# A change to a kernel

A Trainium2 kernel in Tile for eight cores. Each change is traced through the code before it is run; then its result is given, and at the end why.

## The inputs

From the reference program:

~~~python
D_MODEL = 1024
BATCH = 1
SEQ = 256
DEPTH = 1
HEAD_DIM = 64
SWA_Q_HEADS = 8
SWA_KV_HEADS = 2
SWA_GROUP = SWA_Q_HEADS // SWA_KV_HEADS
WINDOW = 128
FOX_HEADS = 8
Q_BLOCK = 128
N_EXPERTS = 32
TOP_K = 4
D_FF = D_MODEL
SWIGLU_LIMIT = 7.0
SWIGLU_ALPHA = 1.702
EXPERT_BLOCK = 256
LN_EPS = 1e-5
DEEPNORM_ALPHA = (2.0 * DEPTH) ** 0.25
DEEPNORM_BETA = (8.0 * DEPTH) ** -0.25
SWA_Q_W = SWA_Q_HEADS * HEAD_DIM
SWA_KV_W = SWA_KV_HEADS * HEAD_DIM
FOX_W = FOX_HEADS * HEAD_DIM
IN_SPLITS = (SWA_Q_W, SWA_KV_W, SWA_KV_W, FOX_W, FOX_W, FOX_W, FOX_HEADS, D_MODEL, D_MODEL)
IN_WIDTH = sum(IN_SPLITS)
kernel_name = 'hybrid_swa_sink_fox_moe_deepnorm'
_drawn_inputs = setup_float32
def setup_float32(seed: int = 0) -> dict:
    key = jax.random.key(0)
    ks = jax.random.split(key, 20)
    beta = DEEPNORM_BETA
    def dense(k, shape, fan_in, scale=1.0):
        return jax.random.normal(k, shape, jnp.float32) * (scale * fan_in ** -0.5)
    kin = jax.random.split(ks[0], len(IN_SPLITS))
    in_scales = (1.0, 1.0, beta, 1.0, 1.0, beta, 1.0, 1.0, 1.0)
    w_in = jnp.concatenate([dense(kin[i], (DEPTH, D_MODEL, w), D_MODEL, in_scales[i]) for i, w in enumerate(IN_SPLITS)], axis=-1)
    return {
        'x': jax.random.normal(ks[1], (BATCH, SEQ, D_MODEL), jnp.float32),
        'w_in': w_in,
        'b_forget': 2.0 + 4.0 * jax.random.uniform(ks[2], (DEPTH, FOX_HEADS), jnp.float32),
        'sink': 0.5 * jax.random.normal(ks[3], (DEPTH, SWA_KV_HEADS, SWA_GROUP), jnp.float32),
        'w_proj_swa': dense(ks[4], (DEPTH, SWA_Q_W, D_MODEL), SWA_Q_W, beta),
        'w_proj_fox': dense(ks[5], (DEPTH, FOX_W, D_MODEL), FOX_W, beta),
        'w_out': dense(ks[6], (DEPTH, D_MODEL, D_MODEL), D_MODEL, beta),
        'ln1_g': 1.0 + 0.02 * jax.random.normal(ks[7], (DEPTH, D_MODEL), jnp.float32),
        'ln1_b': 0.02 * jax.random.normal(ks[8], (DEPTH, D_MODEL), jnp.float32),
        'w_router': dense(ks[9], (DEPTH, D_MODEL, N_EXPERTS), D_MODEL),
        'b_router': 0.01 * jax.random.normal(ks[10], (DEPTH, N_EXPERTS), jnp.float32),
        'w_gate_up': dense(ks[11], (DEPTH, N_EXPERTS, D_MODEL, 2 * D_FF), D_MODEL, beta),
        'b_gate_up': 0.01 * jax.random.normal(ks[12], (DEPTH, N_EXPERTS, 2 * D_FF), jnp.float32),
        'w_down': dense(ks[13], (DEPTH, N_EXPERTS, D_FF, D_MODEL), D_FF, beta),
        'b_down': 0.01 * jax.random.normal(ks[14], (DEPTH, N_EXPERTS, D_MODEL), jnp.float32),
        'ln2_g': 1.0 + 0.02 * jax.random.normal(ks[15], (DEPTH, D_MODEL), jnp.float32),
        'ln2_b': 0.02 * jax.random.normal(ks[16], (DEPTH, D_MODEL), jnp.float32),
    }
def setup_float32(seed=0):
    import zlib
    import numpy as np
    out = dict(_drawn_inputs(seed))
    spreads = {}
    factors = {'b_forget': 41.224,
     'sink': 24.195,
     'b_router': 6.54,
     'b_gate_up': 26.253,
     'b_down': 8.0,
     'ln2_g': 8.11,
     'ln2_b': 8.14}
    for name, (base, spread) in spreads.items():
        noise = np.random.default_rng([zlib.crc32(name.encode()), seed]).standard_normal(out[name].shape)
        drawn = base * np.exp(spread * noise) if base else spread * noise
        out[name] = __import__('jax').numpy.asarray(drawn.astype(out[name].dtype))
    for name, factor in factors.items():
        out[name] = (out[name] * factor).astype(out[name].dtype)
    return out
def setup_inputs():
    return {k: jnp.asarray(v).astype(jnp.bfloat16) for k, v in setup_float32(0).items()}
~~~

## The kernel

This version passes the check below.

~~~python
import numpy as np
from concourse import mybir
import concourse.bass as bass
BF = mybir.dt.bfloat16
F32 = mybir.dt.float32
I32 = mybir.dt.int32
OP = mybir.AluOpType
AF = mybir.ActivationFunctionType
AX = mybir.AxisListType
C8 = ("core_a", "core_b", "hbm")
GROUPS = [list(range(8))]
ALPHA = 2.0 ** 0.25
EPS = 1e-5
NEG = -1.0e30
CAP = 64
NCH = 25
NCH2 = 6
NA = 6
NB1 = 3
NB2 = 4
ORDER = [(0, 0), (0, 1), (1, 0), (0, 2), (1, 1), (0, 3), (1, 2), (1, 3)]
PAYW = 98
NG = 2
def input_shard_spec():
    return {
        "w_gate_up": (None, C8, None, None),
        "b_gate_up": (None, C8, None),
        "w_down": (None, C8, None, None),
        "b_down": (None, C8, None),
        "w_proj_swa": (None, None, C8),
        "w_proj_fox": (None, None, C8),
        "w_out": (None, None, C8),
    }
def _flag_table():
    t = np.zeros((8, 128, 16), np.float32)
    slopes = 2.0 ** (-np.arange(1, 9, dtype=np.float64))
    for c in range(8):
        task, qb = c // 2, c % 2
        f = 1.0 if task >= 2 else 0.0
        row = np.zeros(16, np.float32)
        row[0] = 0.125 * (qb == 0)
        row[1] = 0.125 * (qb == 1)
        row[2] = f
        row[3] = 1.0 - f
        row[4] = -f
        row[5] = 128.0 * qb
        row[6] = 128.0 if f == 0 else 1.0e9
        row[7] = NEG * f
        for j in range(4):
            row[8 + j] = -slopes[4 * task + j] if f == 0 else 0.0
        row[12] = 128.0 * c
        row[13] = 128.0 * c - 512.0
        t[c] = row[None, :]
    return t
def kernel(tc, ins, outs):
    nc = tc.nc
    V, S, T, P, Y = nc.vector, nc.scalar, nc.tensor, nc.gpsimd, nc.sync
    pid = nc.partition_id()
    u = (pid // 2) % 2
    f4 = pid // 4
    uf = pid // 6
    q_off = (pid // 2) * 256 + f4 * 256
    k_off = u * 64 + f4 * 768 + uf * 192 + 512
    v_off = u * 64 + f4 * 1152 + uf * 192 + 640
    flags_d = nc.inline_tensor(_flag_table(), name="core_flags")
    w_in = ins["w_in"][0]
    sync_dep = mybir.DependencyInfo(mybir.DependencyClass.Sync, mybir.DependencyReason.DATA)
    with (
        tc.sbuf_pool(name="wp", bufs=1) as wp,
        tc.sbuf_pool(name="cp", bufs=1) as cp,
        tc.psum_pool(name="pp", bufs=8) as pp,
    ):
        spc = tc.sbuf_pool(name="sp", bufs=1)
        G1 = cp.tile([128, 8, 256], BF, name="G1")
        G2 = cp.tile([128, 8, 256], BF, name="G2")
        G3 = cp.tile([128, 8, 2, PAYW], F32, name="G3")
        G1f = G1[:].rearrange("p r f -> p (r f)")
        rt0 = G1f[:, 0:1536].rearrange("p (t f) -> p t f", t=2)
        rt1 = G1f[:, 1536:2048].rearrange("p (t f) -> p t f", t=2)
        G5 = G2
        ccm = tc.collective(replica_groups=GROUPS, shared_outs=[G1[:], G2[:], G3[:]], sems=5 + NG)
        cc = ccm.__enter__()
        def exchange(i, dst, src, pattern="R p f -> S p R f", kind="repeat"):
            r = cc.sems[i]
            inc = cc.remote_dma_broadcast_einops(dst, src, remote_sem=r, **{kind: pattern})
            cc.wait_inc(r, inc, acquire=[dst])
        sp = spc.__enter__()
        def bank(name, dt=F32):
            n = 512 if dt == F32 else 1024
            return pp.tile([128, n], dt, name=name, tag="bank")
        flags = cp.tile([128, 16], F32, name="flags")
        xs = cp.tile([128, 2, 1024], BF, name="xs")
        xv = ins["x"][0].rearrange("(t p) d -> p t d", p=128)
        Y.dma_start(out=xs[:, 0, :], in_=xv[:, 0, :])
        S.dma_start(out=xs[:, 1, :], in_=xv[:, 1, :])
        wps = cp.tile([128, 4, 128], BF, name="wps")
        wpf = cp.tile([128, 4, 128], BF, name="wpf")
        S.dma_start(out=wps[:].rearrange("p (t i) n -> p t (i n)", i=2), in_=ins["w_proj_swa"][0].rearrange("(t p i) n -> p t (i n)", p=128, i=2))
        S.dma_start(out=wpf[:].rearrange("p (t i) n -> p t (i n)", i=2), in_=ins["w_proj_fox"][0].rearrange("(t p i) n -> p t (i n)", p=128, i=2))
        Y.dma_start(out=flags[:], in_=flags_d[bass.ds(pid, 1), :, :].rearrange("o p f -> (o p) f"))
        wkv = sp.tile([128, 8, 512], BF, name="wkv")
        wq = sp.tile([128, 8, 256], BF, name="wq")
        wf = sp.tile([128, 8, 4], BF, name="wf")
        wg = sp.tile([128, 8, 256], BF, name="wg")
        wv = w_in.rearrange("(k p) n -> p k n", p=128)
        Y.dma_start(out=wf[:], in_=wv[:, :, bass.ds(u * 4 + 2304, 4)])
        bfg = cp.tile([1, 4], BF, name="bfg")
        Y.dma_start(out=bfg[:], in_=ins["b_forget"][:, bass.ds(u * 4, 4)])
        snk = cp.tile([1, 4], BF, name="snk")
        Y.dma_start(out=snk[:], in_=ins["sink"][0, bass.ds(u, 1), :])
        for h in range(2):
            kk = slice(4 * h, 4 * h + 4)
            Y.dma_start(out=wkv[:, kk, 0:256], in_=wv[:, kk, bass.ds(k_off, 256)])
            Y.dma_start(out=wkv[:, kk, 256:512], in_=wv[:, kk, bass.ds(v_off, 256)])
        Y.dma_start(out=wq[:], in_=wv[:, :, bass.ds(q_off, 256)])
        Y.dma_start(out=wg[:, :, 0:128], in_=wv[:, :, bass.ds(pid * 128 + 2312, 128)])
        Y.dma_start(out=wg[:, :, 128:256], in_=wv[:, :, bass.ds(pid * 128 + 3336, 128)])
        wo = cp.tile([128, 8, 128], BF, name="wo")
        Y.dma_start(out=wo[:], in_=ins["w_out"][0].rearrange("(k p) n -> p k n", p=128))
        bt = cp.tile([128, 4, 128], BF, name="bt")
        bd = cp.tile([4, 1024], BF, name="bd")
        lnr = cp.tile([4, 4, 256], BF, name="lnr")
        plan = [(kind, e, k) for kind, e in ORDER for k in range(8 if kind == 0 else 4)]
        chunks = {}
        def load_chunk(i):
            kind, e, k = plan[i]
            if NCH <= i < NCH + NCH2:
                w = sp.tile([128, 2048], BF, name=f"w{i}", tag="wchunk2", bufs=NCH2)
            else:
                w = wp.tile([128, 2048], BF, name=f"w{i}", tag="wchunk", bufs=NCH)
            if kind == 0:
                d = Y.dma_start(out=w[:], in_=ins["w_gate_up"][0, e, k * 128:(k + 1) * 128, :])
            elif e == 3:
                src = ins["w_down"][0, e, :, k * 256:(k + 1) * 256].rearrange("(k p) n -> p k n", p=128)
                for h in range(2 if k == 3 else 1):
                    ks = slice(4 * h, 4 * h + 4) if k == 3 else slice(0, 8)
                    d = Y.dma_start(out=w[:].rearrange("p (k n) -> p k n", k=8)[:, ks, :], in_=src[:, ks, :])
            else:
                src = ins["w_down"][0, e, k * 256:(k + 1) * 256, :].rearrange("(i p) n -> p i n", p=128)
                d = Y.dma_start(out=w[:].rearrange("p (i n) -> p i n", i=2), in_=src)
            chunks[plan[i]] = w
            return d
        def load_chunks(n, after=None):
            for _ in range(n):
                if len(chunks) == 48:
                    return
                d = load_chunk(len(chunks))
                if after is not None:
                    tc.add_manual_dep(d.ins, after.ins.name, sync_dep, reason="leave the queues to the exchange")
        load_chunks(NA)
        wrk = cp.tile([128, 8, 32], BF, name="wrk")
        Y.dma_start(out=wrk[:], in_=ins["w_router"][0].rearrange("(p k) n -> p k n", k=8))
        gbk = cp.tile([128, 2, 8], BF, name="gbk")
        Y.dma_start(out=gbk[:, 0, :], in_=ins["ln1_g"][0].rearrange("(p k) -> p k", k=8))
        Y.dma_start(out=gbk[:, 1, :], in_=ins["ln1_b"][0].rearrange("(p k) -> p k", k=8))
        wro = cp.tile([128, 32], BF, name="wro")
        Y.dma_start(out=wro[:], in_=ins["w_router"][0, bass.ds(pid * 128, 128), :])
        gco = cp.tile([128, 1], BF, name="gco")
        Y.dma_start(out=gco[:], in_=ins["ln1_g"][0, bass.ds(pid * 128, 128)].unsqueeze(1))
        br = cp.tile([1, 32], BF, name="br")
        Y.dma_start(out=br[:], in_=ins["b_router"][:])
        gb1 = cp.tile([1, 2, 1024], BF, name="gb1")
        Y.dma_start(out=gb1[:, 0, :], in_=ins["ln1_g"][:])
        Y.dma_start(out=gb1[:, 1, :], in_=ins["ln1_b"][:])
        ALL = {mybir.EngineType.PE, mybir.EngineType.DVE, mybir.EngineType.Activation, mybir.EngineType.Pool}
        msm = tc.manual_schedule(engines=ALL)
        msm.__enter__()
        D0 = cp.tile([128, 256], F32, name="D0")
        P.iota(D0[:], pattern=[[-1, 256]], base=0, channel_multiplier=1, allow_small_or_imprecise_dtypes=True)
        ones = cp.tile([128, 128], BF, name="ones")
        V.memset(ones[:], 1.0)
        zer = cp.tile([128, 512], BF, name="zer")
        V.memset(zer[:], 0.0)
        dmy = cp.tile([128, 4], F32, name="dmy")
        V.memset(dmy[:], 1.0)
        S.activation(dmy[:, 0:1], dmy[:, 1:2], AF.Ln)
        S.activation(dmy[:, 0:1], dmy[:, 1:2], AF.Exp)
        ident = cp.tile([128, 128], BF, name="ident")
        V.tensor_scalar(ident[:], D0[:, 0:128], 0.0, None, OP.is_equal)
        triA = cp.tile([128, 256], F32, name="triA")
        V.tensor_scalar(triA[:], D0[:], 0.0, None, OP.is_le)
        jv = sp.tile([128, 4, 128], F32, name="jv")
        P.iota(jv[:], pattern=[[-1, 4], [0, 128]], base=0, channel_multiplier=1, allow_small_or_imprecise_dtypes=True)
        c3 = sp.tile([96, 256], BF, name="c3")
        P.memset(c3[:], 0.0)
        wup = bank("wup")
        for i in range(8):
            T.matmul(wup[:], ones[:], zer[:], start=True, stop=True)
        Dq = sp.tile([128, 256], F32, name="Dq")
        V.tensor_scalar(Dq[:], D0[:], flags[:, 5:6], None, OP.add)
        Mk = sp.tile([128, 256], F32, name="Mk")
        Mk2 = sp.tile([128, 256], F32, name="Mk2")
        V.tensor_scalar(Mk[:], Dq[:], 0.0, NEG, OP.is_lt, OP.mult)
        xT = sp.tile([128, 8, 256], BF, name="xT")
        for h in range(2):
            px = bank(f"px{h}", BF)
            for t in range(2):
                for kk in range(4):
                    k = 4 * h + kk
                    T.transpose(px[:, kk * 256 + t * 128: kk * 256 + (t + 1) * 128],
                                xs[:, t, k * 128:(k + 1) * 128], ident[:])
            (V.tensor_copy if h == 0 else S.copy)(out=xT[:, 4 * h:4 * h + 4, :].rearrange("p k t -> p (k t)"), in_=px[:])
        xTq = sp.tile([128, 8, 128], BF, name="xTq")
        P.tensor_copy(out=xTq[:], in_=xT[:, :, bass.ds((pid % 2) * 128, 128)])
        selK = sp.tile([128, 4, 128], BF, name="selK")
        sK2 = sp.tile([128, 4, 128], BF, name="sK2")
        pf = bank("pf")
        for t in range(2):
            for k in range(8):
                T.matmul(pf[:, t * 4:(t + 1) * 4], xT[:, k, t * 128:(t + 1) * 128], wf[:, k, :], start=(k == 0), stop=False)
            T.matmul(pf[:, t * 4:(t + 1) * 4], ones[0:1, :], bfg[:], start=False, stop=True)
        T.matmul(pf[:, 8:12], ones[0:1, :], snk[:], start=True, stop=True)
        kveff = sp.tile([128, 2, 512], BF, name="kveff")
        pk = [bank(f"pkv{t}") for t in range(2)]
        for h in range(2):
            for t in range(2):
                for k in range(4 * h, 4 * h + 4):
                    T.matmul(pk[t][:], xT[:, k, t * 128:(t + 1) * 128], wkv[:, k, :], start=(k == 0), stop=(k == 7))
        zf = sp.tile([128, 12], F32, name="zf")
        V.tensor_copy(out=zf[:], in_=pf[:, 0:12])
        az = sp.tile([128, 8], F32, name="az")
        V.scalar_tensor_tensor(out=az[:], in0=zf[:, 0:8], scalar=-1.0, in1=zf[:, 0:8], op0=OP.mult, op1=OP.min)
        S.activation(az[:], az[:], AF.Exp)
        S.activation(az[:], az[:], AF.Ln, bias=1.0)
        V.tensor_scalar(Mk2[:], Dq[:], flags[:, 6:7], NEG, OP.is_ge, OP.mult)
        V.tensor_tensor(out=Mk[:], in0=Mk[:], in1=Mk2[:], op=OP.add)
        bias = sp.tile([128, 2, 2, 256], BF, name="bias")
        for j in range(4):
            V.scalar_tensor_tensor(out=bias[:, j % 2, j // 2, :], in0=Dq[:], scalar=flags[:, 8 + j:9 + j],
                                   in1=Mk[:], op0=OP.mult, op1=OP.add)
        V.tensor_scalar(selK[:], jv[:], 0.0, None, OP.is_equal)
        for sft in (32.0, 64.0):
            V.scalar_tensor_tensor(out=selK[:], in0=jv[:], scalar=sft, in1=selK[:], op0=OP.is_equal, op1=OP.add)
        lf = sp.tile([128, 2, 4], F32, name="lf")
        lff = lf[:].rearrange("p t j -> p (t j)")
        V.scalar_tensor_tensor(out=lff, in0=zf[:, 0:8], scalar=0.0, in1=az[:], op0=OP.min, op1=OP.subtract)
        V.tensor_scalar(lff, lff, flags[:, 4:5], None, OP.mult)
        crow = bank("crow")
        T.matmul(crow[0:4, 0:256], lf[:, 0, :], triA[:], start=True, stop=False)
        T.matmul(crow[0:4, 128:256], lf[:, 1, :], triA[:, 0:128], start=False, stop=True)
        nsk = sp.tile([128, 4], F32, name="nsk")
        V.tensor_scalar(nsk[:].rearrange("p (a b) -> p a b", a=2),
                        zf[:, 8:12].rearrange("p (b a) -> p a b", a=2), flags[:, 3:4], flags[:, 7:8], OP.mult, OP.add)
        V.tensor_scalar(nsk[:], nsk[:], -1.0, None, OP.mult)
        r1 = sp.tile([4, 256], F32, name="r1")
        md = sp.tile([4, 256], BF, name="md")
        V.tensor_copy(out=c3[0:4, :], in_=crow[0:4, 0:256])
        V.tensor_tensor(out=r1[:], in0=crow[0:4, 0:256], in1=c3[0:4, :], op=OP.subtract)
        V.tensor_copy(out=md[:], in_=r1[:])
        V.tensor_copy(out=c3[32:36, :], in_=md[:])
        V.tensor_tensor(out=c3[64:68, :], in0=r1[:], in1=md[:], op=OP.subtract)
        pq = bank("pq")
        for k in range(8):
            T.matmul(pq[:, 0:256], xTq[:, k, :], wq[:, k, :], start=(k == 0), stop=(k == 7))
        ps = [bank(f"ps{par}") for par in range(2)]
        for par in range(2):
            T.matmul(ps[par][:], ident[:], bias[:, par, :, :].rearrange("p a k -> p (a k)"), start=True, stop=False,
                     skip_group_check=True)
            for pr in range(2):
                T.matmul(ps[par][:, pr * 256:(pr + 1) * 256], selK[0:96, 2 * pr + par, :], c3[:], start=False, stop=False,
                         skip_group_check=True)
        qeff = sp.tile([128, 256], BF, name="qeff")
        for t in range(2):
            tmp = sp.tile([128, 2, 4, 64], F32, name=f"kvt{t}", tag="kvt", bufs=2)
            pk4 = pk[t][:].rearrange("p (c j d) -> p c j d", c=2, j=4)
            S.activation(tmp[:], pk4[:, :, 0:1, :].to_broadcast([128, 2, 4, 64]), AF.Copy, scale=flags[:, 3:4])
            V.scalar_tensor_tensor(out=kveff[:, t, :], in0=pk[t][:], scalar=flags[:, 2:3],
                                   in1=tmp[:].rearrange("p c j d -> p (c j d)"), op0=OP.mult, op1=OP.add)
        S.activation(qeff[:], pq[:, 0:256], AF.Copy, scale=0.125)
        pt = bank("pqkT", BF)
        for t in range(2):
            for pr in range(2):
                o = 256 + pr * 256 + t * 128
                T.transpose(pt[:, o:o + 128], kveff[:, t, pr * 128:(pr + 1) * 128], ident[:])
        for pr in range(2):
            T.transpose(pt[:, pr * 128:(pr + 1) * 128], qeff[:, pr * 128:(pr + 1) * 128], ident[:])
        qkT = sp.tile([128, 768], BF, name="qkT")
        V.tensor_copy(out=qkT[:], in_=pt[:, 0:768])
        mx = sp.tile([128, 4], F32, name="mx")
        nm = sp.tile([128, 4], F32, name="nm")
        pb = sp.tile([128, 4, 256], BF, name="pb")
        rs = sp.tile([128, 4], F32, name="rs")
        es = sp.tile([128, 4], F32, name="es")
        for par in range(2):
            rows = slice(64 * par, 64 * par + 64)
            for pr in range(2):
                T.matmul(ps[par][:, pr * 256:(pr + 1) * 256], qkT[rows, pr * 128:(pr + 1) * 128],
                         qkT[rows, 256 + pr * 256:512 + pr * 256], start=False, stop=True, skip_group_check=True)
        for par in range(2):
            jj = slice(2 * par, 2 * par + 2)
            V.reduce_max(out=mx[:, jj], in_=ps[par][:].rearrange("p (a k) -> p a k", a=2), axis=AX.X)
            V.scalar_tensor_tensor(out=nm[:, jj], in0=mx[:, jj], scalar=-1.0, in1=nsk[:, jj], op0=OP.mult, op1=OP.min)
            for pr in range(2):
                j = 2 * par + pr
                S.activation(pb[:, j, :], ps[par][:, pr * 256:(pr + 1) * 256], AF.Exp, bias=nm[:, j:j + 1],
                             accum_out=rs[:, j:j + 1])
        V.tensor_tensor(out=es[:], in0=nm[:], in1=nsk[:], op=OP.subtract)
        S.activation(es[:], es[:], AF.Exp)
        pg = bank("pg")
        for g in range(2):
            for k in range(8):
                T.matmul(pg[:, g * 256:(g + 1) * 256], wg[:, k, g * 128:(g + 1) * 128], xT[:, k, :],
                         start=(k == 0), stop=(k == 7))
        PT = sp.tile([128, 8, 128], BF, name="PT")
        pTs = []
        for par in range(2):
            pT = bank(f"pT{par}", BF)
            for jj in range(2):
                for kt in range(2):
                    o = (jj * 2 + kt) * 128
                    T.transpose(pT[:, o:o + 128], pb[:, 2 * par + jj, kt * 128:(kt + 1) * 128], ident[:])
            pTs.append(pT)
            V.tensor_copy(out=PT[:, 4 * par:4 * par + 4, :].rearrange("p a q -> p (a q)"), in_=pT[:, 0:512])
        V.tensor_tensor(out=rs[:], in0=rs[:], in1=es[:], op=OP.add)
        V.reciprocal(rs[:], rs[:])
        pav = [bank(f"pav{par}") for par in range(2)]
        att = sp.tile([128, 2, 2, 64], BF, name="att")
        for par in range(2):
            for pr in range(2):
                j = 2 * pr + par
                jj = par * 2 + pr
                for kt in range(2):
                    T.matmul(pav[par][:, pr * 64:(pr + 1) * 64], PT[:, jj * 2 + kt, :],
                             kveff[:, kt, 256 + j * 64:320 + j * 64], start=(kt == 0), stop=(kt == 1))
            V.tensor_tensor(out=att[:, :, par, :], in0=pav[par][:, 0:128].rearrange("p (b d) -> p b d", b=2),
                            in1=rs[:, 2 * par:2 * par + 2].unsqueeze(2).to_broadcast([128, 2, 64]), op=OP.mult)
        paT = bank("paT", BF)
        for pr in range(2):
            T.transpose(paT[:, pr * 128:(pr + 1) * 128], att[:].rearrange("p b a (d i) -> p i (b a d)", i=2)[:, pr, :], ident[:])
        attT = sp.tile([128, 256], BF, name="attT")
        a_done = V.tensor_copy(out=attT[:], in_=paT[:, 0:256])
        exchange(0, G1[:], attT[:])
        load_chunks(NB1, a_done)
        sg = sp.tile([128, 512], F32, name="sg")
        S.activation(sg[:], pg[:], AF.Sigmoid)
        S.activation(dmy[:, 0:1], sg[:, 0:1], AF.Exp)
        gbc = sp.tile([128, 2, 8, 128], BF, name="gbc")
        P.tensor_copy(out=gbc[:], in_=gbk[:].unsqueeze(3).to_broadcast([128, 2, 8, 128]))
        gcf = cp.tile([128, 1], F32, name="gcf")
        V.tensor_copy(out=gcf[:], in_=gco[:])
        gwr = cp.tile([128, 34], F32, name="gwr")
        V.memset(gwr[:], 1.0)
        V.tensor_scalar(gwr[:, 0:32], wro[:], gcf[:, 0:1], None, OP.mult)
        xTo = sp.tile([128, 256], F32, name="xTo")
        V.tensor_scalar(xTo[:].unsqueeze(1), xT[:, bass.ds(pid, 1), :], ALPHA, None, OP.mult)
        pcol = bank("pcol")
        for i in range(2):
            for k in range(8):
                T.matmul(pcol[:, i * 8 + k:i * 8 + k + 1], gb1[:, i, k * 128:(k + 1) * 128], ones[0:1, 0:1],
                         start=True, stop=True)
        gcol = cp.tile([128, 16], F32, name="gcol")
        V.tensor_copy(out=gcol[:], in_=pcol[:, 0:16])
        py = bank("py")
        for half, w in ((0, wps), (1, wpf)):
            for t in range(2):
                for pr in range(2):
                    R = 2 * (2 * half + t)
                    T.matmul(py[:, half * 256:(half + 1) * 256], w[:, 2 * t + pr, :],
                             G1[:, R:R + 2, pr * 128:(pr + 1) * 128],
                             start=(t == 0 and pr == 0), stop=(t == 1 and pr == 1))
        mx2 = sp.tile([128, 512], F32, name="mx2")
        V.tensor_tensor(out=mx2[:], in0=py[:], in1=sg[:], op=OP.mult)
        mixT = sp.tile([128, 256], BF, name="mixT")
        m_done = V.tensor_tensor(out=mixT[:], in0=mx2[:, 0:256], in1=mx2[:, 256:512], op=OP.add)
        exchange(1, G2[:], mixT[:])
        load_chunks(NB2, m_done)
        pc12 = bank("pc12")
        for i in range(2):
            for k in range(8):
                T.matmul(pc12[:, i * 32:(i + 1) * 32], gbc[:, i, k, :], wrk[:, k, :], start=(k == 0), stop=(k == 7 and i == 0))
        T.matmul(pc12[:, 32:64], ones[0:1, :], br[:], start=False, stop=True)
        C12 = cp.tile([128, 64], F32, name="C12")
        V.tensor_copy(out=C12[:], in_=pc12[:, 0:64])
        ustr = cp.tile([128, 128], BF, name="ustr")
        V.tensor_scalar(ustr[:], D0[:, 0:128], 0.0, None, OP.is_lt)
        mhalf = cp.tile([128, 2], F32, name="mhalf")
        P.memset(mhalf[:], -0.5)
        iot = cp.tile([128, CAP], F32, name="iot")
        P.iota(iot[:], pattern=[[1, CAP]], base=0, channel_multiplier=0, allow_small_or_imprecise_dtypes=True)
        mv4 = cp.tile([128, 32, 4], F32, name="mv4")
        P.iota(mv4[:], pattern=[[-4, 32], [0, 4]], base=0, channel_multiplier=1, allow_small_or_imprecise_dtypes=True)
        tv = cp.tile([128, 136], F32, name="tv")
        P.iota(tv[:], pattern=[[-1, 136]], base=8, channel_multiplier=4, allow_small_or_imprecise_dtypes=True)
        tv2 = cp.tile([128, 136], F32, name="tv2")
        P.iota(tv2[:], pattern=[[-1, 136]], base=8, channel_multiplier=8, allow_small_or_imprecise_dtypes=True)
        qv = cp.tile([4, 32, 4], F32, name="qv")
        P.iota(qv[:], pattern=[[0, 32], [-1, 4]], base=0, channel_multiplier=1, allow_small_or_imprecise_dtypes=True)
        selv = sp.tile([128, 512], F32, name="selv")
        P.iota(selv[:], pattern=[[-1, 8], [0, 64]], base=0, channel_multiplier=1, allow_small_or_imprecise_dtypes=True)
        selG = cp.tile([128, 512], BF, name="selG")
        V.tensor_scalar(selG[:], selv[:], 0.0, None, OP.is_equal)
        selU = cp.tile([128, 512], BF, name="selU")
        V.tensor_scalar(selU[:], selv[:], 8.0, None, OP.is_equal)
        P.memset(bt[:], 0.0)
        po = bank("po")
        for k in range(8):
            T.matmul(po[:, 0:256], wo[:, k, :], G2[:, k, :], start=(k == 0), stop=(k == 7))
        rT = sp.tile([128, 256], F32, name="rT")
        V.tensor_tensor(out=rT[:], in0=po[:, 0:256], in1=xTo[:], op=OP.add)
        rTb = sp.tile([128, 256], BF, name="rTb")
        S.copy(out=rTb[:], in_=rT[:])
        rsq = sp.tile([128, 256], F32, name="rsq")
        V.tensor_tensor(out=rsq[:], in0=rT[:], in1=rT[:], op=OP.mult)
        pay = sp.tile([128, 2, PAYW], F32, name="pay")
        pst1 = bank("pst1")
        for t in range(2):
            tt = slice(t * 128, (t + 1) * 128)
            T.matmul(pst1[:, t * 34:t * 34 + 33], rT[:, tt], gwr[:, 0:33], start=True, stop=True)
        prg = bank("prg", BF)
        for t in range(2):
            T.transpose(prg[:, t * 128:(t + 1) * 128], rTb[:, t * 128:(t + 1) * 128], ident[:])
        for t in range(2):
            tt = slice(t * 128, (t + 1) * 128)
            T.matmul(pst1[:, t * 34 + 33:t * 34 + 34], rsq[:, tt], gwr[:, 33:34], start=True, stop=True)
        S.copy(out=pay[:, :, 0:64].bitcast(BF), in_=prg[:, 0:256].rearrange("p (t c) -> p t c", t=2))
        r_done = V.tensor_copy(out=pay[:, :, 64:PAYW], in_=pst1[:, 0:68].rearrange("p (t c) -> p t c", t=2))
        exchange(2, G3[:].rearrange("p r t c -> p r (t c)"), pay[:].rearrange("p t c -> p (t c)"))
        spc.__exit__(None, None, None)
        spc = tc.sbuf_pool(name="sp2", bufs=1, reuse_waits="tile")
        sp = spc.__enter__()
        d = Y.dma_start(out=bt[0:16, :, :], in_=ins["b_gate_up"][0].rearrange("e (m f) -> m e f", f=128))
        tc.add_manual_dep(d.ins, r_done.ins.name, sync_dep, reason="leave the queues to the exchange")
        Y.dma_start(out=bd[:], in_=ins["b_down"][0])
        for i, n in enumerate(("ln1_g", "ln1_b", "ln2_g", "ln2_b")):
            Y.dma_start(out=lnr[:, i, :], in_=ins[n][0].rearrange("(q f) -> q f", q=4))
        load_chunks(NCH + NCH2 - len(chunks), r_done)
        Ls = sp.tile([128, 2, 34], F32, name="Ls")
        V.reduce_sum(out=Ls[:], in_=G3[:, :, :, 64:PAYW].rearrange("p r t c -> p t c r"), axis=AX.X)
        nmean = sp.tile([128, 2], F32, name="nmean")
        V.tensor_scalar(nmean[:], Ls[:, :, 32], -1.0 / 1024, None, OP.mult)
        m2 = sp.tile([128, 2], F32, name="m2")
        V.tensor_tensor(out=m2[:], in0=nmean[:], in1=nmean[:], op=OP.mult)
        rstd = sp.tile([128, 2], F32, name="rstd")
        V.scalar_tensor_tensor(out=rstd[:], in0=Ls[:, :, 33], scalar=1.0 / 1024, in1=m2[:], op0=OP.mult, op1=OP.subtract)
        V.tensor_scalar(rstd[:], rstd[:], 0.0, EPS, OP.max, OP.add)
        P.tensor_tensor(out=rstd[:], in0=rstd[:], in1=mhalf[:], op=OP.pow)
        nmr = sp.tile([128, 2], F32, name="nmr")
        V.tensor_tensor(out=nmr[:], in0=nmean[:], in1=rstd[:], op=OP.mult)
        hn = sp.tile([128, 2, 1024], BF, name="hn")
        for t in range(2):
            S.activation(hn[:, t, :].rearrange("p (r c) -> p r c", r=8), G3[:, :, t, 0:64].bitcast(BF), AF.Identity,
                         bias=nmr[:, t:t + 1], scale=rstd[:, t:t + 1])
        lg = sp.tile([128, 2, 32], F32, name="lg")
        t8 = sp.tile([128, 2, 8], F32, name="t8")
        m4b = sp.tile([128, 2, 4], BF, name="m4b")
        for t in range(2):
            V.scalar_tensor_tensor(out=lg[:, t, :], in0=C12[:, 0:32], scalar=nmr[:, t:t + 1], in1=C12[:, 32:64],
                                   op0=OP.mult, op1=OP.add)
        for t in range(2):
            V.scalar_tensor_tensor(out=lg[:, t, :], in0=Ls[:, t, 0:32], scalar=rstd[:, t:t + 1], in1=lg[:, t, :],
                                   op0=OP.mult, op1=OP.add)
        for t in range(2):
            V.max(out=t8[:, t, :], in_=lg[:, t, :])
        for t in range(2):
            V.tensor_scalar(m4b[:, t, :], lg[:, t, bass.ds(pid * 4, 4)], t8[:, t, 3:4], None, OP.is_ge)
        pc = bank("pc")
        T.matmul(pc[:, 0:4], ustr[:], m4b[:, 0, :], start=True, stop=True)
        T.matmul(pc[:, 4:8], ones[:], m4b[:, 0, :], start=True, stop=False)
        T.matmul(pc[:, 4:8], ustr[:], m4b[:, 1, :], start=False, stop=True)
        ps4 = sp.tile([128, 2, 4], F32, name="ps4")
        m4f = sp.tile([128, 8], F32, name="m4f")
        V.tensor_scalar(m4f[:], m4b[:].rearrange("p t e -> p (t e)"), -1.0e4, 1.0e4, OP.mult, OP.add)
        V.tensor_tensor(out=ps4[:].rearrange("p t e -> p (t e)"), in0=pc[:, 0:8], in1=m4f[:], op=OP.add)
        oh = sp.tile([128, 2, 4, CAP], BF, name="oh")
        for t in range(2):
            V.tensor_tensor(out=oh[:, t, :, :], in0=iot[:].unsqueeze(1).to_broadcast([128, 4, CAP]),
                            in1=ps4[:, t, :].unsqueeze(2).to_broadcast([128, 4, CAP]), op=OP.is_equal)
        xe = sp.tile([128, 8, 256], BF, name="xe")
        for h in range(4):
            pe = bank(f"pe{h}")
            for kk in range(2):
                k = 2 * h + kk
                for t in range(2):
                    T.matmul(pe[:, kk * 256:(kk + 1) * 256], hn[:, t, k * 128:(k + 1) * 128],
                             oh[:, t, :, :].rearrange("p e s -> p (e s)"), start=(t == 0), stop=(t == 1))
                if kk == 0:
                    V.tensor_scalar(xe[:, k, :], pe[:, 0:256], gcol[:, k:k + 1], gcol[:, 8 + k:9 + k], OP.mult, OP.add)
                else:
                    S.activation(xe[:, k, :], pe[:, 256:512], AF.Identity, bias=gcol[:, 8 + k:9 + k], scale=gcol[:, k:k + 1])
        msm.__exit__(None, None, None)
        nt = sp.tile([128, 2], F32, name="nt")
        gt = sp.tile([128, 2, 32], F32, name="gt")
        den = sp.tile([128, 2], F32, name="den")
        V.tensor_scalar(nt[:], t8[:, :, 0], -1.0, None, OP.mult)
        for t in range(2):
            S.activation(gt[:, t, :], lg[:, t, :], AF.Exp, bias=nt[:, t:t + 1])
        S.activation(dmy[:, 2:3], gt[:, 1, 0:1], AF.Sigmoid)
        for t in range(2):
            V.scalar_tensor_tensor(out=gt[:, t, :], in0=lg[:, t, :], scalar=t8[:, t, 3:4], in1=gt[:, t, :],
                                   op0=OP.is_ge, op1=OP.mult)
        V.reduce_sum(out=den[:], in_=gt[:], axis=AX.X)
        V.reciprocal(den[:], den[:])
        g4b = sp.tile([128, 2, 4], BF, name="g4b")
        V.tensor_tensor(out=g4b[:], in0=gt[:, :, bass.ds(pid * 4, 4)], in1=den[:].unsqueeze(2).to_broadcast([128, 2, 4]), op=OP.mult)
        ohg = sp.tile([128, 2, 4, CAP], BF, name="ohg")
        V.tensor_tensor(out=ohg[:].rearrange("p t e s -> p (t e) s"), in0=oh[:].rearrange("p t e s -> p (t e) s"),
                        in1=g4b[:].rearrange("p t e -> p (t e)").unsqueeze(2).to_broadcast([128, 8, CAP]), op=OP.mult)
        blk = cp.tile([128, 128], F32, name="blk")
        mv4f = mv4[:].rearrange("p m q -> p (m q)")
        V.tensor_scalar(blk[:], mv4f, 0.0, 0.25, OP.is_ge, OP.mult)
        V.scalar_tensor_tensor(out=blk[:], in0=mv4f, scalar=3.5, in1=blk[:], op0=OP.is_lt, op1=OP.mult)
        own = cp.tile([128, 2, 136], BF, name="own")
        for t in range(2):
            V.tensor_scalar(own[:, t, :], tv[:], flags[:, 12 + t:13 + t], None, OP.is_equal)
        sums = cp.tile([128, 136], BF, name="sums")
        V.tensor_scalar(sums[:], tv2[:], 0.0, None, OP.is_equal)
        for r in range(1, 9):
            V.scalar_tensor_tensor(out=sums[:], in0=tv2[:], scalar=128.0 * r, in1=sums[:], op0=OP.is_equal, op1=OP.add)
        part0 = sp.tile([128, 2, 768], BF, name="part0")
        part1 = sp.tile([128, 2, 256], BF, name="part1")
        ats, sgs = {}, {}
        ysb = [sp.tile([128, 1024], BF, name=f"ysb{p}") for p in range(2)]
        acc = []
        def gate_up(e):
            ga = bank(f"ga{e}")
            ua = bank(f"ua{e}")
            T.matmul(ga[:], bt[:, e, :], selG[:], start=True, stop=False, skip_group_check=True)
            T.matmul(ua[:], bt[:, e, :], selU[:], start=True, stop=False, skip_group_check=True)
            for k in range(8):
                w = chunks[0, e, k]
                for m in range(16):
                    dst = ga if m < 8 else ua
                    mm = m % 8
                    T.matmul(dst[:, mm * 64:(mm + 1) * 64], w[:, m * 128:(m + 1) * 128], xe[:, k, e * 64:(e + 1) * 64],
                             start=False, stop=(k == 7), skip_group_check=True)
            us = sp.tile([128, 512], F32, name=f"us{e}", tag="us", bufs=1)
            S.copy(out=us[:], in_=ua[:])
            gs = sp.tile([128, 512], F32, name=f"gs{e}", tag="gs", bufs=1)
            V.tensor_scalar(gs[:], ga[:], 7.0, None, OP.min)
            sgm = sp.tile([128, 512], F32, name=f"sgm{e}", tag="sgm", bufs=1)
            S.activation(sgm[:], gs[:], AF.Sigmoid, scale=1.702)
            V.tensor_scalar(us[:], us[:], 7.0, -7.0, OP.min, OP.max)
            V.scalar_tensor_tensor(out=us[:], in0=us[:], scalar=1.0, in1=gs[:], op0=OP.add, op1=OP.mult)
            at = sp.tile([128, 512], BF, name=f"at{e}", tag="at", bufs=2)
            V.tensor_tensor(out=at[:], in0=us[:], in1=sgm[:], op=OP.mult)
            ats[e], sgs[e] = at, sgm
        def down(e):
            off = (e % 2) * 64
            ys, at = ysb[e // 2], ats[e]
            if e < 3:
                yp = [bank(f"y{e}_{n}") for n in range(2)]
                for c in range(4):
                    w = chunks[1, e, c]
                    for i in range(2):
                        k = 2 * c + i
                        for n in range(2):
                            T.matmul(yp[n][off:off + 64, :], at[:, k * 64:(k + 1) * 64],
                                     w[:, i * 1024 + n * 512:i * 1024 + (n + 1) * 512], start=(k == 0), stop=(k == 7))
                V.tensor_copy(out=ys[off:off + 64, 0:512], in_=yp[0][off:off + 64, :])
                S.copy(out=ys[off:off + 64, 512:1024], in_=yp[1][off:off + 64, :])
                if e == 1:
                    for t in range(2):
                        for n in range(2):
                            T.matmul(acc[t][n][:], cw[:, 0, :].rearrange("s (p t) -> s t p", t=2)[:, t, :], ys[:, n * 512:(n + 1) * 512],
                                     start=False, stop=False, skip_group_check=True)
                return
            for c in range(5):
                if c < 4:
                    w = chunks[1, e, c]
                    yq = bank(f"y3_{c}")
                    for k in range(8):
                        T.matmul(yq[64:128, 0:256], at[:, k * 64:(k + 1) * 64], w[:, k * 256:(k + 1) * 256],
                                 start=(k == 0), stop=(k == 7))
                    S.copy(out=ys[64:128, c * 256:(c + 1) * 256], in_=yq[64:128, 0:256])
                if c > 0:
                    b = c - 1
                    n, h = divmod(b, 2)
                    cs = slice(h * 256, (h + 1) * 256)
                    for t in range(2):
                        T.matmul(acc[t][n][:, cs], cw[:, 1, :].rearrange("s (p t) -> s t p", t=2)[:, t, :],
                                 ys[:, b * 256:(b + 1) * 256], start=False, stop=True, skip_group_check=True)
                    for t in range(2):
                        dst = part0[:, t, b * 256:(b + 1) * 256] if b < 3 else part1[:, t, :]
                        (V.tensor_copy if t == 0 or b < 3 else S.copy)(out=dst, in_=acc[t][n][:, cs])
                    if b == 2:
                        exchange(3, rt0, part0[:], "R (S p) t f -> S (R p) t f", "rearrange")
        gate_up(0)
        pcb = bank("pcb", BF)
        for pr in range(2):
            for t in range(2):
                o = pr * 256 + t * 128
                T.transpose(pcb[:, o:o + 128], ohg[:, t, 2 * pr:2 * pr + 2, :].rearrange("p e s -> p (e s)"), ident[:])
        for t in range(2):
            T.transpose(pcb[0:4, 512 + t * 128:640 + t * 128], g4b[:, t, :], ident[:])
        cw = sp.tile([128, 2, 256], BF, name="cw")
        V.tensor_copy(out=cw[:].rearrange("p a t -> p (a t)"), in_=pcb[:, 0:512])
        g4T = cp.tile([4, 256], BF, name="g4T")
        V.tensor_copy(out=g4T[:], in_=pcb[0:4, 512:768])
        selQ = sp.tile([4, 32, 4], BF, name="selQ")
        V.tensor_scalar(selQ[:], qv[:], 0.0, None, OP.is_equal)
        lnq = sp.tile([128, 4, 256], F32, name="lnq")
        for i in range(2):
            plq = bank(f"plq{i}")
            T.matmul(plq[:], selQ[:].rearrange("p m q -> p (m q)"), lnr[:, 2 * i:2 * i + 2, :], start=True, stop=True)
            S.copy(out=lnq[:, 2 * i:2 * i + 2, :].rearrange("p i f -> p (i f)"), in_=plq[:])
        pres = bank("pres")
        for q in range(4):
            for t in range(2):
                T.matmul(pres[:, 0:256], own[:, t, 8 - q:136 - q], hn[:, t, q * 256:(q + 1) * 256],
                         start=(q == 0 and t == 0), stop=(q == 3 and t == 1))
        rsf = sp.tile([128, 256], F32, name="rsf")
        V.scalar_tensor_tensor(out=rsf[:], in0=pres[:, 0:256], scalar=ALPHA, in1=lnq[:, 0, :], op0=OP.mult, op1=OP.mult)
        res = sp.tile([128, 256], BF, name="res")
        V.scalar_tensor_tensor(out=res[:], in0=lnq[:, 1, :], scalar=ALPHA, in1=rsf[:], op0=OP.mult, op1=OP.add)
        acc += [[bank(f"acc{t}{n}") for n in range(2)] for t in range(2)]
        for t in range(2):
            for n in range(2):
                T.matmul(acc[t][n][:], g4T[:].rearrange("e (p t) -> e t p", t=2)[:, t, :], bd[:, n * 512:(n + 1) * 512], start=True, stop=False,
                         skip_group_check=True)
        load_chunks(48 - len(chunks))
        epsc = cp.tile([128, 1], F32, name="epsc")
        P.memset(epsc[:], EPS)
        fin = None
        for kind, e in ORDER[1:]:
            if (kind, e) == (1, 3):
                msm = tc.manual_schedule(engines={mybir.EngineType.PE, mybir.EngineType.DVE, mybir.EngineType.Activation})
                msm.__enter__()
            (gate_up if kind == 0 else down)(e)
            if (kind, e) == (0, 3):
                S.activation(dmy[:, 3:4], sgs[3][:, 0:1], AF.Sqrt)
        exchange(4, rt1, part1[:], "R (S p) t f -> S (R p) t f", "rearrange")
        fin = bank("fin")
        T.matmul(fin[:, 0:256], ident[:], res[:], start=True, stop=False)
        for q in range(4):
            for t in range(2):
                r = rt0[:, t, q * 256:(q + 1) * 256] if q < 3 else rt1[:, t, :]
                o = 8 - 4 * t - q
                T.matmul(fin[:, 0:256], sums[:, o:o + 128], r, start=False, stop=(q == 3 and t == 1))
        st2 = sp.tile([128, 6], F32, name="st2")
        V.bn_stats(out=st2[:], in_=fin[:, 0:256])
        mv2 = sp.tile([128, 2], F32, name="mv2")
        V.bn_aggr(out=mv2[:], in_=st2[:])
        V.scalar_tensor_tensor(out=mv2[:, 1:2], in0=mv2[:, 0:1], scalar=mv2[:, 0:1], in1=mv2[:, 1:2], op0=OP.mult, op1=OP.add)
        pst = bank("pst")
        T.matmul(pst[:, 0:2], blk[:], mv2[:], start=True, stop=True)
        ms = sp.tile([128, 2], F32, name="ms")
        V.tensor_copy(out=ms[:], in_=pst[:, 0:2])
        vr = sp.tile([128, 1], F32, name="vr")
        V.scalar_tensor_tensor(out=vr[:], in0=ms[:, 0:1], scalar=ms[:, 0:1], in1=ms[:, 1:2], op0=OP.mult, op1=OP.subtract)
        V.tensor_scalar(vr[:], vr[:], 0.0, None, OP.min)
        S.activation(vr[:], vr[:], AF.Sqrt, bias=epsc[:], scale=-1.0)
        yn = sp.tile([128, 256], F32, name="yn")
        V.scalar_tensor_tensor(out=yn[:], in0=fin[:, 0:256], scalar=ms[:, 0:1], in1=lnq[:, 2, :], op0=OP.subtract, op1=OP.mult)
        V.reciprocal(vr[:], vr[:])
        yo = sp.tile([128, 256], BF, name="yo")
        V.scalar_tensor_tensor(out=yo[:], in0=yn[:], scalar=vr[:], in1=lnq[:, 3, :], op0=OP.mult, op1=OP.add)
        msm.__exit__(None, None, None)
        ov = outs[0][0].rearrange("(r m) (q f) -> (m q) r f", r=8, q=4)
        for h in range(NG):
            hs = slice(h * 128 // NG, (h + 1) * 128 // NG)
            exchange(5 + h, G5[hs, :, :], yo[hs, :])
        for h in range(NG):
            hs = slice(h * 128 // NG, (h + 1) * 128 // NG)
            (Y if h % 2 == 0 else S).dma_start(out=ov[hs, :, :], in_=G5[hs, :, :])
        ccm.__exit__(None, None, None)
        spc.__exit__(None, None, None)
~~~

## The check

Each version is built for the chip and then run in the instruction-level simulator with its race detector on. The run must end, and the outputs must be finite and agree with the reference within bounds. A version can fail by a data race, a semaphore race, a deadlock, NaN or inf, wrong values, a read of memory that it has not written, or a refusal by the build. The simulator fills memory that was never written with NaN and refuses most reads of bytes that still belong to an earlier tile. Tile gives a tile its slot at its first write; tiles of one tag take their slots in the order in which the code first writes them, while other ready work may be reordered; a deadlock over slots is found when the kernel is built. The race detector takes semaphore waits and drains, with what follows from them, as order. Queue order serves between TensorE's matmuls and transposes, except in the row-tile case below; on another engine it does not order a compute instruction's write after an earlier compute instruction's read, whatever the distance. It also counts as data races, when nothing orders them, two engines on one PSUM bank and 32-partition quadrant, reads included; two matmuls from different row tiles of one tiling mode into one bank and quadrant; and two Pool instructions in which different Q7 cores both read or both write the same 16 partitions, the cores being counted from each operand's start partition. A wait on an engine's compute instruction covers its earlier compute instructions. Most reads of SBUF or PSUM bytes last written under another tensor's name are refused, padding included.

## Change 1, to the kernel above

~~~diff
--- before.py
+++ after.py
@@ -20,7 +20,8 @@
 NB2 = 4
 ORDER = [(0, 0), (0, 1), (1, 0), (0, 2), (1, 1), (0, 3), (1, 2), (1, 3)]
 PAYW = 98
-NG = 2
+NG = 4
+PIECES = [(0, 2), (2, 3), (3, 4)]
 def input_shard_spec():
     return {
         "w_gate_up": (None, C8, None, None),
@@ -75,10 +76,9 @@
         G2 = cp.tile([128, 8, 256], BF, name="G2")
         G3 = cp.tile([128, 8, 2, PAYW], F32, name="G3")
         G1f = G1[:].rearrange("p r f -> p (r f)")
-        rt0 = G1f[:, 0:1536].rearrange("p (t f) -> p t f", t=2)
-        rt1 = G1f[:, 1536:2048].rearrange("p (t f) -> p t f", t=2)
+        rts = [G1f[:, a * 512:b * 512].rearrange("p (t f) -> p t f", t=2) for a, b in PIECES]
         G5 = G2
-        ccm = tc.collective(replica_groups=GROUPS, shared_outs=[G1[:], G2[:], G3[:]], sems=5 + NG)
+        ccm = tc.collective(replica_groups=GROUPS, shared_outs=[G1[:], G2[:], G3[:]], sems=3 + len(PIECES) + NG)
         cc = ccm.__enter__()
         def exchange(i, dst, src, pattern="R p f -> S p R f", kind="repeat"):
             r = cc.sems[i]
@@ -497,7 +497,7 @@
                         in1=g4b[:].rearrange("p t e -> p (t e)").unsqueeze(2).to_broadcast([128, 8, CAP]), op=OP.mult)
         blk = cp.tile([128, 128], F32, name="blk")
         mv4f = mv4[:].rearrange("p m q -> p (m q)")
-        V.tensor_scalar(blk[:], mv4f, 0.0, 0.25, OP.is_ge, OP.mult)
+        V.tensor_scalar(blk[:], mv4f, 0.0, 1.0 / 1024, OP.is_ge, OP.mult)
         V.scalar_tensor_tensor(out=blk[:], in0=mv4f, scalar=3.5, in1=blk[:], op0=OP.is_lt, op1=OP.mult)
         own = cp.tile([128, 2, 136], BF, name="own")
         for t in range(2):
@@ -506,8 +506,7 @@
         V.tensor_scalar(sums[:], tv2[:], 0.0, None, OP.is_equal)
         for r in range(1, 9):
             V.scalar_tensor_tensor(out=sums[:], in0=tv2[:], scalar=128.0 * r, in1=sums[:], op0=OP.is_equal, op1=OP.add)
-        part0 = sp.tile([128, 2, 768], BF, name="part0")
-        part1 = sp.tile([128, 2, 256], BF, name="part1")
+        parts = [sp.tile([128, 2, (b - a) * 256], BF, name=f"part{i}") for i, (a, b) in enumerate(PIECES)]
         ats, sgs = {}, {}
         ysb = [sp.tile([128, 1024], BF, name=f"ysb{p}") for p in range(2)]
         acc = []
@@ -549,31 +548,32 @@
                 V.tensor_copy(out=ys[off:off + 64, 0:512], in_=yp[0][off:off + 64, :])
                 S.copy(out=ys[off:off + 64, 512:1024], in_=yp[1][off:off + 64, :])
                 if e == 1:
-                    for t in range(2):
-                        for n in range(2):
-                            T.matmul(acc[t][n][:], cw[:, 0, :].rearrange("s (p t) -> s t p", t=2)[:, t, :], ys[:, n * 512:(n + 1) * 512],
-                                     start=False, stop=False, skip_group_check=True)
+                    for q in range(4):
+                        combine(q, 0)
                 return
-            for c in range(5):
-                if c < 4:
-                    w = chunks[1, e, c]
-                    yq = bank(f"y3_{c}")
-                    for k in range(8):
-                        T.matmul(yq[64:128, 0:256], at[:, k * 64:(k + 1) * 64], w[:, k * 256:(k + 1) * 256],
-                                 start=(k == 0), stop=(k == 7))
-                    S.copy(out=ys[64:128, c * 256:(c + 1) * 256], in_=yq[64:128, 0:256])
-                if c > 0:
-                    b = c - 1
-                    n, h = divmod(b, 2)
-                    cs = slice(h * 256, (h + 1) * 256)
-                    for t in range(2):
-                        T.matmul(acc[t][n][:, cs], cw[:, 1, :].rearrange("s (p t) -> s t p", t=2)[:, t, :],
-                                 ys[:, b * 256:(b + 1) * 256], start=False, stop=True, skip_group_check=True)
-                    for t in range(2):
-                        dst = part0[:, t, b * 256:(b + 1) * 256] if b < 3 else part1[:, t, :]
-                        (V.tensor_copy if t == 0 or b < 3 else S.copy)(out=dst, in_=acc[t][n][:, cs])
-                    if b == 2:
-                        exchange(3, rt0, part0[:], "R (S p) t f -> S (R p) t f", "rearrange")
+            for c in range(4):
+                w = chunks[1, e, c]
+                yq = bank(f"y3_{c}")
+                for k in range(8):
+                    if c > 0 and k == 4:
+                        finish(c - 1)
+                    T.matmul(yq[64:128, 0:256], at[:, k * 64:(k + 1) * 64], w[:, k * 256:(k + 1) * 256],
+                             start=(k == 0), stop=(k == 7))
+                S.copy(out=ys[64:128, c * 256:(c + 1) * 256], in_=yq[64:128, 0:256])
+            finish(3)
+        def combine(q, pair):
+            for t in range(2):
+                T.matmul(acc[q][:, t * 256:(t + 1) * 256], cw[:, pair, :].rearrange("s (p t) -> s t p", t=2)[:, t, :],
+                         ysb[pair][:, q * 256:(q + 1) * 256], start=False, stop=(pair == 1), skip_group_check=True)
+        def finish(q):
+            combine(q, 1)
+            i = [q < b for a, b in PIECES].index(True)
+            a, b = PIECES[i]
+            for t in range(2):
+                (V.tensor_copy if t == 0 else S.copy)(out=parts[i][:, t, (q - a) * 256:(q - a + 1) * 256],
+                                                      in_=acc[q][:, t * 256:(t + 1) * 256])
+            if q == b - 1:
+                exchange(3 + i, rts[i], parts[i][:], "R (S p) t f -> S (R p) t f", "rearrange")
         gate_up(0)
         pcb = bank("pcb", BF)
         for pr in range(2):
@@ -602,11 +602,11 @@
         V.scalar_tensor_tensor(out=rsf[:], in0=pres[:, 0:256], scalar=ALPHA, in1=lnq[:, 0, :], op0=OP.mult, op1=OP.mult)
         res = sp.tile([128, 256], BF, name="res")
         V.scalar_tensor_tensor(out=res[:], in0=lnq[:, 1, :], scalar=ALPHA, in1=rsf[:], op0=OP.mult, op1=OP.add)
-        acc += [[bank(f"acc{t}{n}") for n in range(2)] for t in range(2)]
-        for t in range(2):
-            for n in range(2):
-                T.matmul(acc[t][n][:], g4T[:].rearrange("e (p t) -> e t p", t=2)[:, t, :], bd[:, n * 512:(n + 1) * 512], start=True, stop=False,
-                         skip_group_check=True)
+        acc += [bank(f"acc{q}") for q in range(4)]
+        for q in range(4):
+            for t in range(2):
+                T.matmul(acc[q][:, t * 256:(t + 1) * 256], g4T[:].rearrange("e (p t) -> e t p", t=2)[:, t, :],
+                         bd[:, q * 256:(q + 1) * 256], start=True, stop=False, skip_group_check=True)
         load_chunks(48 - len(chunks))
         epsc = cp.tile([128, 1], F32, name="epsc")
         P.memset(epsc[:], EPS)
@@ -618,23 +618,22 @@
             (gate_up if kind == 0 else down)(e)
             if (kind, e) == (0, 3):
                 S.activation(dmy[:, 3:4], sgs[3][:, 0:1], AF.Sqrt)
-        exchange(4, rt1, part1[:], "R (S p) t f -> S (R p) t f", "rearrange")
         fin = bank("fin")
         T.matmul(fin[:, 0:256], ident[:], res[:], start=True, stop=False)
         for q in range(4):
             for t in range(2):
-                r = rt0[:, t, q * 256:(q + 1) * 256] if q < 3 else rt1[:, t, :]
+                i = [q < b for a, b in PIECES].index(True)
+                c = q - PIECES[i][0]
+                r = rts[i][:, t, c * 256:(c + 1) * 256]
                 o = 8 - 4 * t - q
                 T.matmul(fin[:, 0:256], sums[:, o:o + 128], r, start=False, stop=(q == 3 and t == 1))
-        st2 = sp.tile([128, 6], F32, name="st2")
-        V.bn_stats(out=st2[:], in_=fin[:, 0:256])
         mv2 = sp.tile([128, 2], F32, name="mv2")
-        V.bn_aggr(out=mv2[:], in_=st2[:])
-        V.scalar_tensor_tensor(out=mv2[:, 1:2], in0=mv2[:, 0:1], scalar=mv2[:, 0:1], in1=mv2[:, 1:2], op0=OP.mult, op1=OP.add)
+        xsq = sp.tile([128, 256], F32, name="xsq")
+        S.activation(xsq[:], fin[:, 0:256], AF.Square, accum_out=mv2[:, 1:2])
+        V.reduce_sum(out=mv2[:, 0:1], in_=fin[:, 0:256], axis=AX.X)
         pst = bank("pst")
         T.matmul(pst[:, 0:2], blk[:], mv2[:], start=True, stop=True)
-        ms = sp.tile([128, 2], F32, name="ms")
-        V.tensor_copy(out=ms[:], in_=pst[:, 0:2])
+        ms = pst
         vr = sp.tile([128, 1], F32, name="vr")
         V.scalar_tensor_tensor(out=vr[:], in0=ms[:, 0:1], scalar=ms[:, 0:1], in1=ms[:, 1:2], op0=OP.mult, op1=OP.subtract)
         V.tensor_scalar(vr[:], vr[:], 0.0, None, OP.min)
@@ -648,7 +647,7 @@
         ov = outs[0][0].rearrange("(r m) (q f) -> (m q) r f", r=8, q=4)
         for h in range(NG):
             hs = slice(h * 128 // NG, (h + 1) * 128 // NG)
-            exchange(5 + h, G5[hs, :, :], yo[hs, :])
+            exchange(3 + len(PIECES) + h, G5[hs, :, :], yo[hs, :])
         for h in range(NG):
             hs = slice(h * 128 // NG, (h + 1) * 128 // NG)
             (Y if h % 2 == 0 else S).dma_start(out=ov[hs, :, :], in_=G5[hs, :, :])
~~~

### Trace

1. The diff, hunk by hunk.
 - `NG` goes from 2 to 4, and `PIECES = [(0, 2), (2, 3), (3, 4)]` is new.
 - `rt0`/`rt1` become `rts`, three views of G1. The semaphore count is `3 + len(PIECES) + NG`.
 - `blk` is scaled by 1/1024 where it was 0.25.
 - `part0`/`part1` become `parts`.
 - `down` is rewritten: expert 1 calls `combine(q, 0)`, expert 3 calls `finish` inside its k loop. `combine` and `finish` are new.
 - `acc` is indexed by column quarter q, with both t halves in one PSUM bank. It is opened by eight matmuls, where four stood.
 - The exchange after the loop is gone. The `fin` reads use `rts`.
 - `bn_stats`/`bn_aggr` are replaced by a ScalarE Square with `accum_out` and a VectorE `reduce_sum`.
 - `ms = pst` replaces an SBUF copy.
 - The final exchanges start at semaphore 6.

2. Semaphores. The count is 3 + 3 + 4 = 10. Used are 0, 1, 2; `3 + i` for i = 0, 1, 2, giving 3, 4, 5; then `3 + len(PIECES) + h` for h = 0..3, giving 6..9. Each index has one exchange and one `cc.wait_inc`. No index is shared, so two transfers cannot fill one another's count.

3. Shapes of the pieces. `rts` covers G1f columns 0:1024, 1024:1536 and 1536:2048; with t=2 the f widths are 512, 256 and 256. `parts` has widths 512, 256 and 256, so source and destination match.
 - `finish(0)`: `[q < b ...]` is [True, True, True], i=0, columns 0:256, and 0 is not b-1=1.
 - `finish(1)`: i=0, columns 256:512, exchange 3.
 - `finish(2)`: [False, True, True], i=1, columns 0:256, exchange 4.
 - `finish(3)`: i=2, exchange 5.

 The `fin` loop uses the same index, with c = 0, 1, 0, 0. Every byte read from `rts` has been named as a destination and acquired by its exchange. The three views are disjoint.

4. The final pieces. `hs` is 0:32, 32:64, 64:96, 96:128. Each is a legal quadrant slice of `yo` and `G5`, and the output DMAs use the same slices. Nothing overlaps.

5. Names and order in `down`. `combine` is defined after `down`, but before the first call of `down` in the `ORDER[1:]` loop; `acc` and `cw` are filled by then. For c=1, four matmuls of `yq` run, then `finish(0)`, then k=4..7. `finish(0)` reads `ysb[1][:, 0:256]`: rows 0:64 come from `down(2)`, rows 64:128 from `S.copy(out=ys[64:128, c * 256:(c + 1) * 256], ...)` traced for c=0. It writes bank `acc[0]`, not the bank of `yq`, and with `start=False`, so it does not touch the bits of the open `yq` group. For c=3 it is `finish(2)`, and `finish(3)` follows the loop. This closes.

6. Bank slots. `acc` holds 4 of 8. `gate_up` takes 2 (`ga`, `ua`) and `down` takes 2 for `yp`, or `yq` one at a time: at most 8 live. At the end `fin` and `pst` need two, and `pst` now lives until `yn`. Nothing after it needs that slot. No slot cycle appears.

7. Two engines on one bank. `finish` has VectorE read `acc[q][:, 0:256]` and ScalarE read `acc[q][:, 256:512]`, in one bank. Likewise Square and `reduce_sum` both read `fin`. Is that a collision? Tile tracks overlap per bank and serializes two engines on one bank, and these operands are ordinary tile accesses that it sees. The `mv2` writes go to separate columns, and the `pst` matmul depends on both. No race follows.

8. Opening of `acc`. The lines are `for q in range(4): for t in range(2): T.matmul(acc[q][:, t * 256:(t + 1) * 256], ..., start=True, stop=False, skip_group_check=True)`. A bank has 512 fp32 columns, so t=0 is columns 0:256 and t=1 is columns 256:512 of the same bank, all four quadrants. Does the second `start=True` harm the first half? The Trainium skill's PSUM page states that a first matmul clears the written bits over the whole 2 KiB bank in the quadrants it writes, whichever columns it writes; the data stays.

 By hand for q=0:
 - t=0, start: clears all bits, writes the gated `b_down` sum for even tokens into 0:256, sets bits 0:256.
 - t=1, start: clears all 512 bits, writes 256:512, sets bits 256:512 only. Columns 0:256 hold the bias with bits clear.
 - `combine(0, 0)`, t=0, `start=False`: bits clear, so it overwrites; the bias is lost and bits 0:256 are set. t=1 accumulates correctly.
 - `combine(0, 1)`: both halves accumulate.

 The same happens for q=1, 2 and 3. The t=0 half of every core's partial therefore lacks its `b_down` term. Before the change each bank had one start over all 512 columns. `skip_group_check=True` lets the lines through without the group check.

9. Are other multi-group banks a counterexample? `pf`, `pg`, `py` and `pc12` finish one group before the next start in the bank, and a finished group needs no bits. `ps`, `ga` and `ua` use one whole-bank start. None contradicts step 8.

10. Size of the loss. `b_down` is 0.01 × 8 × `dense`-free normal, about 0.08 per element. The four gates sum to one, so even tokens lose roughly 0.04 to 0.08 per element before the last LayerNorm, whose gain is about 8. That gives an error of some tenths in half of the rows. The input factor on `b_down` makes the term visible, though the exact bound is not printed.

11. Statistics. `blk` at 1/1024 times the sums over four rows of 256 gives the mean and the mean square; `vr` = mean² − E[x²], then min 0, then Sqrt with scale −1. The algebra is right. The operands need care: `V.scalar_tensor_tensor(out=vr[:], in0=ms[:, 0:1], scalar=ms[:, 0:1], in1=ms[:, 1:2], ...)` with `ms = pst` has two tensor inputs in PSUM. The PSUM page says that a VectorE instruction may take one; the second is read as zeros with no error. Then `vr` = mean² ≥ 0, min gives 0, Sqrt gives √1e-5 ≈ 0.0032, and the reciprocal is about 316 instead of about 1. All rows would be wildly scaled. Whether the build refuses such an operand pair is not settled by any printed line. The pointer scalar in `yn` does not count as a tensor input, so that line is legal.

12. Space. `parts` has the bytes of the old pair; `xsq` adds 1 KiB per partition, and `st2` and `ms` are removed. Growth is small.

13. Weighing. Semaphores, shapes, slots and engine order close. Two faults remain. The second start in each `acc` bank is certain on every schedule: finite values, with the bias missing from even tokens. The two-PSUM operand of `vr` gives gross wrong values by the hardware's rule, or a refusal if the builder checks it. The forecast is wrong values, with a build refusal as the alternative.

Verdict before the run: it gives wrong values (chance of passing: 4 in 100).

### Result

The version was refused by the build.

~~~text
ValueError: I-1488: both tensor inputs of this Vector instruction are in PSUM, and the engine takes the second as zeros. Copy one of them to SBUF first
I-1488 was traced at kernel.py:700
~~~

## Trying a fix

Step 11 found I-1488: in `vr`'s `scalar_tensor_tensor`, `ms = pst` makes in0 and in1 both PSUM tensors. The mean square can be a pointer scalar instead. Step 8's second start in each `acc` bank is hidden behind this refusal; only t=0 may start.

~~~diff
--- before.py
+++ after.py
@@ -607,5 +607,5 @@
             for t in range(2):
                 T.matmul(acc[q][:, t * 256:(t + 1) * 256], g4T[:].rearrange("e (p t) -> e t p", t=2)[:, t, :],
-                         bd[:, q * 256:(q + 1) * 256], start=True, stop=False, skip_group_check=True)
+                         bd[:, q * 256:(q + 1) * 256], start=(t == 0), stop=False, skip_group_check=True)
         load_chunks(48 - len(chunks))
         epsc = cp.tile([128, 1], F32, name="epsc")
@@ -636,5 +636,5 @@
         ms = pst
         vr = sp.tile([128, 1], F32, name="vr")
-        V.scalar_tensor_tensor(out=vr[:], in0=ms[:, 0:1], scalar=ms[:, 0:1], in1=ms[:, 1:2], op0=OP.mult, op1=OP.subtract)
+        V.tensor_scalar(vr[:], ms[:, 0:1], ms[:, 0:1], ms[:, 1:2], OP.mult, OP.subtract)
         V.tensor_scalar(vr[:], vr[:], 0.0, None, OP.min)
         S.activation(vr[:], vr[:], AF.Sqrt, bias=epsc[:], scale=-1.0)
~~~

The `vr` line keeps one PSUM tensor input and two fp32 pointer scalars, with the same arithmetic. In each `acc` bank t=0 clears the bits once; t=1 finds its columns clear and overwrites, so both biases survive. No tile or semaphore is added. Left open are the space for `xsq`, which the refused build may not have reached, PSUM pointer scalars, and the Square and `reduce_sum` reads of `fin`. A pass is more likely than not. Chance of passing: 77 in 100.

The patched version passed the check.

The run confirms that the patched version builds and passes the check; it was not run on a chip. The `tensor_scalar` line cures the refusal, adds no order and keeps `ms = pst`, so no part of the change is given up. The `start=(t == 0)` hunk was never run without the other, and no run showed the fault it mends, so it is not proven. It rests on t=0 staying ahead of t=1 in the queue.

## Why change 1 failed

The rule that decides the case is the one on the Trainium skill's PSUM page: a VectorE instruction may take at most one tensor input from PSUM, and pointer scalars do not count. Before the change, `V.tensor_copy(out=ms[:], in_=pst[:, 0:2])` protected the `vr` line, because both of its tensor inputs then lay in SBUF.

On a chip. The build refuses this version, so no program exists and nothing reaches a chip.

The trace in hindsight. Step 11 found the right instruction and rule, but left open "Whether the build refuses such an operand pair is not settled by any printed line". Step 13 ranked wrong values above a refusal. The printed ValueError shows that the build refuses such a pair, and a refusal precedes any run, so step 13 and the verdict put the two outcomes in the wrong order.

Step 8's fault, two `start=True` matmuls per `acc` bank, rests on the PSUM page's clearing rule. No run showed it alone: the failing version was not built, and the patched version changes both lines.

Step 6 counts 4 + 2 + 2 as at most 8 live, which holds. Step 9's reason for `pf` holds: each of its groups ends before the next starts. Step 10's size is an estimate only.

To carry over. When a change replaces an SBUF copy by the PSUM tile itself, recheck every VectorE instruction that reads that name: at most one tensor input may lie in PSUM, pointer scalars aside, and breaking this is refused at build time, before any wrong value can show.
